# A change to a kernel

A Trainium2 kernel in raw Bass. Each change is traced through the code before it is run; then its result is given, and at the end why.

## The inputs

From the reference program:

~~~python
D_MODEL = 1024
BATCH = 1
SEQ = 256
DEPTH = 2
HEAD_DIM = 64
MIX_WIDTH = D_MODEL
N_HEADS_A = (MIX_WIDTH // 2) // (2 * HEAD_DIM)
DV_A = 2 * HEAD_DIM
N_HEADS_B = (MIX_WIDTH // 2) // HEAD_DIM
DILATED_PATTERNS = ((128, 1), (512, 4), (2048, 16))
N_HEADS_C = (MIX_WIDTH // 2) // HEAD_DIM
MOBA_BLOCK = 256
MOBA_TOPK = 3
MOBA_Q_CHUNK = 16
N_HEADS_D = (MIX_WIDTH // 2) // HEAD_DIM
FORGET_BIAS_INIT = 4.0
Q_BLOCK = 128
NUM_BUCKETS = 32
MAX_DISTANCE = 128
N_BIAS_HEADS = max(N_HEADS_A + N_HEADS_B, N_HEADS_C)
D_FF = -(-8 * D_MODEL // (3 * 256)) * 256
LN_EPS = 1e-5
DEEPNORM_ALPHA = (2 * DEPTH) ** 0.25
DEEPNORM_BETA = (8 * DEPTH) ** -0.25
ATTN_SCALE = HEAD_DIM ** -0.5
AB_SIZES = [N_HEADS_A * 2 * HEAD_DIM, N_HEADS_A * 2 * HEAD_DIM, N_HEADS_A * DV_A,
            N_HEADS_B * HEAD_DIM, N_HEADS_B * HEAD_DIM, N_HEADS_B * HEAD_DIM]
CD_SIZES = [N_HEADS_C * HEAD_DIM] * 3 + [N_HEADS_D * HEAD_DIM] * 3 + [N_HEADS_D]
IN_AB = sum(AB_SIZES)
def setup_inputs(seed=0):
    out = dict(first_inputs(seed))
    for name, value in second_inputs(seed + 1).items():
        if name != "x":
            out[name + "_2"] = value
    return out
def setup_inputs(seed=0):
    import zlib
    import numpy as np
    out = dict(_drawn_inputs(seed))
    spreads = {}
    factors = {'b_ada': 2.987,
     'diff_subln_g': 8.0,
     'forget_b': 24.696,
     'ssd_conv_b_2': 3.359,
     's5_a_re_2': 64.0,
     's5_b_re_2': 2.892,
     's5_b_im_2': 2.887,
     's5_c_re_2': 2.883,
     's5_c_im_2': 2.886,
     's5_b_glu_2': 8.0,
     'attn_q_norm_2': 8.0,
     'attn_k_norm_2': 8.0,
     'attn_rel_bias_2': 8.0,
     'pool_scale_2': 3.12}
    for name, (base, spread) in spreads.items():
        noise = np.random.default_rng([zlib.crc32(name.encode()), seed]).standard_normal(out[name].shape)
        drawn = base * np.exp(spread * noise) if base else spread * noise
        out[name] = jnp.asarray(drawn.astype(out[name].dtype))
    for name, factor in factors.items():
        out[name] = (out[name] * factor).astype(out[name].dtype)
    return out
~~~

## The kernel

This version passes the check below. Parts that the changes do not touch are left out, as marked.

~~~python
from contextlib import ExitStack
import numpy as np
import concourse.bass as bass
from concourse import mybir
F32 = mybir.dt.float32
F32R = mybir.dt.float32r
BF16 = mybir.dt.bfloat16
ACT = mybir.ActivationFunctionType
ALU = mybir.AluOpType
AX = mybir.AxisListType
P = 128
T = 256
# ... lines 13 to 68 left out
def build_program(nc, a, out):
    ctx = ExitStack()
    with ctx:
# ... lines 72 to 75 left out
        bank = [ctx.enter_context(nc.psum_tensor(f"bank{i}", [P, 512], F32)) for i in range(8)]
# ... lines 77 to 84 left out
        aH = sb("aH", [P, 2, T], F32R)
        aL = sb("aL", [P, 2, T], F32R)
        late = sb("late", [P, 10240])
        ident = sb("ident", [P, P])
# ... lines 89 to 220 left out
        sums = carve(small, 8, 4, 2)
# ... lines 222 to 263 left out
        SD = carve(late, 0, 2, 16, P)
        SO = carve(late, 4096, 2, 16, P)
        cosT = carve(late, 8192, 16, CHUNKS)
        sinT = carve(late, 9216, 16, CHUNKS)
        turn5 = carve(late, 8192, 2, 1024)
        CT0 = carve(mix, 8728, 2, 16, 32)
        SD3 = carve(mix, 6168, 2, 16, 32)
        sot = [carve(mix, 7192 + 512 * i, 16, 32) for i in range(2)]
        ML = gate1[:].rearrange("p a (n c) -> p (a n) c", c=P)
        lag = t32[:, 2:4, :].rearrange("p a (b c) -> p (a b) c", c=P)
        uR = t32[:, 4:8, :].rearrange("p a (n c) -> p (a n) c", c=CHUNKS)
        magT = carve(mix, 6168, 16, CHUNKS)
        s5a = [carve(mix, at, 2, 512) for at in (2048, 3072)]
        s5w = carve(mix, 5144, 2, 512)
        gl = carve(mix, 2048, 4, T)
        sig = carve(mix, 3072, 4, T)
        wglu = carve(mix, 7192, 4, 512)
        dskc = carve(small, 184, 4)
        bbin = carve(mix, 2048, 2, 16, 16)
        bb = carve(mix, 2560, 2, 16, 16)
        bbt = carve(mix, 3072, 2, 16, 16)
        tabt = carve(mix, 3584, 2, 16, 32)
        idq = small[:, 456:488]
        def power(k):
            return s5c[:, 3 + 2 * k, :], s5c[:, 4 + 2 * k, :]
        qn, kn = carve(mix, 1024, TT, 512), carve(mix, 3072, TT, 512)
        uTo = carve(mix, 8192, 4, T)
        pool_s = [carve(late, 1024 * i, 4, T) for i in range(3)]
        wpool = carve(late, 3072, 4, P)
        TRD, n_groups = {}, 0
        for name in TR:
            TRD[name] = n_groups
            n_groups += {"o_ab": 2, "o_cd": 0, "o_even": 0, "o_odd": 0}.get(name, 4)
        T32 = {"ab": 0, "cd": 2, "even": 4, "o_even": 6, "f2a": 10, "f1b": 14, "f2b": 18}
        T32_ODD = {"ab": 0, "ff0": 2, "cd": 6, "ff1": 8, "f1a": 12, "even": 16}
        NORMED = {"ff0": 0, "ff1": 1, "f1a": 2}
# ... lines 300 to 308 stand in the diff
        rowL = mix[0:64, SET + 2208:SET + 2336]
        def y_rows(m):
            return bank[2 + m // 2][:].rearrange("p (m j c) -> p m c j", m=2, j=CHUNK)[:, m % 2]
        def by_chunk(z):
            return z.rearrange("p (c j) -> p c j", j=CHUNK)
        def even_pe(pe, mm, cols_unit, part, rows_half, rows_last, narrow, row_bc, keep_busy, turn_tile):
            n0, u0, o0 = START["even"], PROJ["even"], START["o_even"]
            def unit(u):
                pe.wait_ge(proj_evac, u0 + u + EVAC0 - 2)
                cols_unit((n0 + u) % RING, n0 + u, bank[4 + u % 3], "even" if u == 0 else None)
            def gate_units(lo, hi):
                for u in (6, 7):
                    first, end = max(lo - 16 * (u - 6), 0), min(hi - 16 * (u - 6), 16)
                    if first >= end:
                        continue
                    if first == 0:
                        pe.wait_ge(proj_evac, u0 + u + EVAC0 - 2)
                    part((n0 + u) % RING, n0 + u, bank[4 + u % 3], False, first, end)
            def lags():
                for n in range(16):
                    m, q = n // 4, 32 * (n % 4)
                    for at, (lo, size) in enumerate(((0, 32), (32, 96))):
                        for ri in range(2):
                            rhs = CT0[:, ri, n, :] if at == 0 else SO[:, ri, n, 0:96]
                            last = mm(bank[7][q:q + 32, m * P + lo:m * P + lo + size], SD3[:, ri, n, :], rhs,
                                      start=(ri == 0), stop=(ri == 1))
                last.then_inc(ev("lag_mm"), 1)
            def turn_u(h):
                for i in range(8):
                    q = 32 * (i % 4)
                    for j in range(CHUNK):
                        src = by_chunk(uT[:, 2 * h + i // 4, :])[:, :, j]
                        last = mm(bank[7 - h][32 * j:32 * j + 32, CHUNKS * i:CHUNKS * i + CHUNKS], ident[:, q:q + 32], src,
                                  start=True, stop=True)
                last.then_inc(ev("u_mm"), 1)
            def decays(p):
# ... lines 345 to 353 stand in the diff
                if p >= 2:
                    pe.wait_ge(ev("y_read"), p - 1)
                for i in range(2):
                    w, c = W[:, p % 2, i, :], slice(P * p + HD * i, P * p + HD * i + HD)
                    dst = bank[p % 2][HD * i:HD * i + HD, T * (p // 2):T * (p // 2) + T]
                    mm(dst, xdt[:, 0, c], w[:, 0:T], start=True, stop=False, skip_group_check=True)
                    last = mm(dst[:, P:T], xdt[:, 1, c], w[:, T:3 * P], start=False, stop=True, skip_group_check=True)
                last.then_inc(ev("y_mm"), 1)
            def drives(h):
                for n in range(8):
                    for ri in range(2):
                        for q in range(0, P, 32):
                            last = mm(bank[6 + ri][q:q + 32, CHUNKS * n:CHUNKS * n + CHUNKS], SD[:, ri, 8 * h + n, q:q + 32],
                                      uR[:, 8 * h + n, :], start=True, stop=True)
                last.then_inc(ev("s5_drive"), 1)
            def variances(g):
                pe.wait_ge(ev("sq_ready"), g + 1)
                dst = bank[3][:, T * g:T * g + T]
                mm(dst, ones[:], zT[:, 2 * g, :], start=True, stop=False)
                mm(dst, ones[:], zT[:, 2 * g + 1, :], start=False, stop=True).then_inc(ev("var_mm"), 1)
            def local(h):
                for j in range(CHUNK):
                    for i in range(8):
                        q, at = 32 * (i % 4), (i // 4 * CHUNK + j) * CHUNKS
                        mm(bank[2 + h][q:q + 32, at:at + CHUNKS], ML[:, 8 * h + i, 32 * j:32 * j + 32], uR[:, 8 * h + i, :],
                           start=(j == 0 and i < 4), stop=False, skip_group_check=True)
            def states(h):
                pe.wait_ge(ev("s5_states"), h + 1)
                for j in range(CHUNK):
                    for ri in range(2):
                        for i in range(8):
                            q, at = 32 * (i % 4), (i // 4 * CHUNK + j) * CHUNKS
                            back = slice(CHUNKS * i, CHUNKS * i + CHUNKS - 1)
                            last = mm(bank[2 + h][q:q + 32, at + 1:at + CHUNKS], SO[:, ri, 8 * h + i, 32 * j:32 * j + 32],
                                      s5a[h][:, ri, back], start=False, stop=(ri == 1), skip_group_check=True)
                last.then_inc(ev("s5_out"), 1)
            def gates(k):
                pe.wait_ge(ev("gelu_done"), k + 1)
                for o in range(4):
                    last = mm(bank[6 + o // 2][:, (o % 2) * T:(o % 2) * T + T], wglu[:, k, o * P:o * P + P], gl[:, k, :],
                              start=(k == 0 and o % 2 == 0), stop=(k == 3), skip_group_check=True)
# ... lines 395 to 418 left out
            for tt in range(TT):
                for i, src in enumerate((cumT, dtT)):
                    at = 16 * tt + 8 * i
                    last = pe.transpose(bank[2][:, at:at + 8], src[:, tt * P:tt * P + P], ident[0:8, 0:8])
            last.then_inc(ev("dtc_tr"), 1)
            pe.wait_ge(ev("xbc_silu"), 2)
            for tt in range(TT):
                for c in range(4):
                    last = pe.transpose(bank[tt][:, c * P:c * P + P], xbcT[:, c, tt * P:tt * P + P], ident[:])
# ... lines 428 to 486 left out
        def even_act(act_e, A, step, split_py, row_copy, upper_part):
# ... lines 488 to 490 left out
            def first_tap(k):
                act_e.wait_ge(proj_evac, u0 + k + 1 + EVAC0)
                for c in (2 * k, 2 * k + 1):
                    last = A(xbcT[:, c, :], xpad[:, c, 0:T], ACT.Identity, scale=cols[:, C_CONVW + c:C_CONVW + c + 1],
# ... lines 495 to 500 left out
            def copy_u(h):
                act_e.wait_ge(ev("u_mm"), h + 1)
                A(uR[:, 8 * h:8 * h + 8, :], bank[7 - h][:].rearrange("p (n c) -> p n c", c=CHUNKS), ACT.Copy).then_inc(ev("u_turned"), 1)
            def decay(p):
# ... lines 505 to 507 left out
                for i in range(2):
                    h, b = 2 * p + i, bank[2 + p % 2]
                    A(W[:, p % 2, i, 0:T], b[:, T * i:T * i + T], ACT.Relu, scale=-1.0, bias=ccol[:, 0, h:h + 1])
                    last = A(W[:, p % 2, i, T:3 * P], b[:, T * i + P:T * i + T], ACT.Relu, scale=-1.0, bias=ccol[:, 1, h:h + 1])
                last.then_inc(ev("arg_done"), 1)
                act_e.wait_ge(ev("arg_done"), p + 1)
                A(W[:, p % 2], W[:, p % 2], ACT.Exp, scale=-1.0).then_inc(ev("dec_done"), 1)
            def silu_z(g):
                act_e.wait_ge(ev("z_scaled"), g + 1)
                z = zT[:, 2 * g:2 * g + 2, :]
                A(z, z, ACT.Silu).then_inc(ev("z_silu"), 1)
            def square(g):
                act_e.wait_ge(ev("gated"), g + 1)
                A(zT[:, 2 * g:2 * g + 2, :], t32[:, 2 * g:2 * g + 2, :], ACT.Square).then_inc(ev("sq_ready"), 1)
            def deviation(g):
                act_e.wait_ge(ev("var_mm"), g + 1)
                A(zT[:, 2 * g, :], bank[3][:, T * g:T * g + T], ACT.Ln, bias=eps_rms, scale=1.0 / 256).then_inc(ev("std_read"), 1)
                act_e.wait_ge(ev("std_read"), 2 * g + 1)
                A(zT[:, 2 * g, :], zT[:, 2 * g, :], ACT.Exp, scale=-0.5).then_inc(ev("std_read"), 1)
            def gelu(h):
                act_e.wait_ge(ev("s5_out"), h + 1)
                for m in (2 * h, 2 * h + 1):
                    A(by_chunk(gl[:, m, :]), y_rows(m), ACT.Gelu_apprx_tanh).then_inc(ev("gelu_done"), 1)
            used(0)
            row_copy("even")
            split_py(n0 + 3)
            first_tap(0)
            used(1)
            split_py(n0 + 4)
            first_tap(1)
            act_e.wait_ge(ev("dt_abs"), 1)
            step(A(sp8[0], sp8[0], ACT.Exp))
            A(sp8[0], sp8[0], ACT.Ln, bias=1.0).then_inc(ev("dt_ln"), 1)
            A(tri, upper[:], ACT.Exp).then_inc(ev("tri_ready"), 1)
            act_e.wait_ge(ev("lag_mm"), 1)
            A(lag[:, :, 32:P], bank[7][:].rearrange("p (m c) -> p m c", c=P)[:, :, 32:P], ACT.Copy).then_inc(ev("lag_ready"), 1)
            used(2)
            split_py(n0 + 5)
            first_tap(2)
            silu_x(0)
            used(3)
            split_py(n0 + 6)
# ... lines 550 to 556 stand in the diff
            silu_x(2)
            used(5)
            split_py(n0 + 8)
            silu_x(3)
            copy_u(0)
            decay(0)
            copy_u(1)
            act_e.wait_ge(ev("g_mm"), 2)
            A(G[:, 0, P:T], bank[0][:, P:T], ACT.Copy)
            A(G[:, 1, P:T], bank[1][:, P:T], ACT.Copy).then_inc(ev("g_mid"), 1)
            A(magT, s5c[:, 13, :].unsqueeze(2).to_broadcast([P, 16, CHUNKS]), ACT.Copy).then_inc(ev("mag_in"), 1)
            decay(1)
            used(6)
            split_py(n0 + 9)
            decay(2)
            decay(3)
            silu_z(0)
            silu_z(1)
            square(0)
            deviation(0)
            square(1)
            upper_part("o_even", 0)
            deviation(1)
            upper_part("o_even", 1)
            gelu(0)
            split_py(n0 + 10)
            split_py(o0 + 3)
            gelu(1)
            for o in range(4):
                act_e.wait_ge(ev("glu_mm"), o // 2 * 2 + 2)
                A(sig[:, o, :], bank[6 + o // 2][:, (o % 2) * T:(o % 2) * T + T], ACT.Sigmoid, bias=cols[:, C_GLUB + o:C_GLUB + o + 1])\
                    .then_inc(ev("sig_done"), 1)
                if o == 2:
                    upper_part("o_even", 2)
            upper_part("o_even", 3)
            split_py(o0 + 4)
        def even_dve(dve, step, split_py, lower_part):
            TTn, TS, STT = dve.tensor_tensor, dve.tensor_scalar, dve.scalar_tensor_tensor
            n0, u0, o0 = START["even"], PROJ["even"], START["o_even"]
            by_row = rowR[:].unsqueeze(1).to_broadcast([P, 2, T])
# ... lines 597 to 616 left out
            def decay_product(p):
                dve.wait_ge(ev("dec_done"), p + 1)
                g = G[:, p // 2, :].unsqueeze(1).to_broadcast([P, 2, 384])
# ... lines 620 to 690 left out
            dve.tensor_tensor_scan(cumT, ones[0:8, 0:1].to_broadcast([8, T]), sp8[2], 0.0, ALU.mult, ALU.add)\
# ... lines 692 to 700 left out
            TTn(cumL, cumT, cumH.bitcast(F32), ALU.subtract).then_inc(ev("dt_cum"), 1)
# ... lines 702 to 708 left out
            for tt in range(TT):
                last = TTn(xdt[:, tt, :].rearrange("p (h d) -> p h d", d=HD), bank[tt][:].rearrange("p (h d) -> p h d", d=HD),
                           ccol[:, tt, 8:16].unsqueeze(2).to_broadcast([P, 8, HD]), ALU.mult)
# ... lines 712 to 762 left out
        def odd_pe(pe, mm, toks_unit, cols_unit, part, rows_half, row_bc, pair_scores, pair_turn, pair_values, turn_tile):
# ... lines 764 to 766 left out
            def turned(i, src, j, b):
                pe.wait_ge(ev("qk_norm"), i + 1)
                for c in (2 * j, 2 * j + 1):
                    for tt in range(TT):
                        at = (c % 2) * T + tt * P
                        last = pe.transpose(bank[b][:, at:at + P], src[:, tt, c * P:c * P + P], ident[:])
# ... lines 773 to 785 left out
            rows_of = ((aH, aL, 0), (hH, hL, 6), (hH, hL, 0), (hH, hL, 2))
# ... lines 787 to 843 left out
        def odd_act(act_e, A, step, split_py, row_copy, pair_probs, pair_copy, pair_out, pair_direct):
# ... lines 845 to 847 left out
            def evacuate(u, dst, j):
                used(u)
                for tt in range(TT):
                    last = A(dst[:, tt, UC * j:UC * j + UC], bank[u % 2 if u < 6 else u - 4][:, tt * UC:tt * UC + UC], ACT.Copy, scale=rstd[:, tt:tt + 1])
                last.then_inc(proj_evac, 1)
            def deviation(i):
                act_e.wait_ge(ev("qk_var"), i + 1)
                A(qstd[:, i, :], qstat[:, i, :], ACT.Sqrt, bias=eps_rms, scale=1.0 / HD).then_inc(ev("qk_std"), 1)
            def q_copy(j, b):
                act_e.wait_ge(ev("qk_tr"), 2 * j + 1)
                dst = qT[:, 2 * j:2 * j + 2, :].rearrange("p a (b t) -> p (a b) t", t=P)
                A(dst, backwards(bank[b][:]), ACT.Copy, scale=cols[:, C_QN:C_QN + 1]).then_inc(ev("q_done"), 1)
# ... lines 860 to 878 left out
            for g, c in enumerate((2, 3, 6, 7)):
                last = A(t32[:, c, :], bank[6 + g // 2][:, (g % 2) * T:(g % 2) * T + T], ACT.Copy,
                         scale=cols[:, C_PSCALE + g:C_PSCALE + g + 1])
            step(last)
            A(aH[:], t32[:, 2:4, :], ACT.Copy).then_inc(th_ready, 1)
# ... lines 884 to 892 left out
            A(hH[:, 6:8, :], t32[:, 6:8, :], ACT.Copy).then_inc(th_ready, 1)
            pair_probs("odd", 2)
            act_e.wait_ge(o_done, G0 + 1)
            A(hH[:, 0, :], t32[:, 0, :], ACT.Copy)
# ... lines 897 to 905 left out
        def odd_dve(dve, step, split_py, pair_maxima, pair_normalise, lower_parked, lower_direct):
            TTn, TS = dve.tensor_tensor, dve.tensor_scalar
            n0, o0, first = START["odd"], START["o_odd"], 4 * TR["o_odd"]
            def evacuate_u(u):
                dve.wait_ge(unit_used, n0 + u + USED0 + 1)
                src = bank[2 + u][:].rearrange("p (a t) -> p a t", a=2)
                TTn(uTo[:, 2 * u:2 * u + 2, :], src, rowR[:].unsqueeze(1).to_broadcast([P, 2, T]), ALU.mult)\
# ... lines 913 to 918 left out
            def head_norm(i, z, j):
                dve.wait_ge(ev("qk_std"), i + 1)
                step(dve.reciprocal(qstat[:, i, :], qstd[:, i, :]))
                for tt in range(TT):
                    zh = z[:, tt, UC * j:UC * j + UC].rearrange("p (h d) -> p h d", d=HD)
                    last = TTn(zh, zh, qstat[:, i, 4 * tt:4 * tt + 4].unsqueeze(2).to_broadcast([P, 4, HD]), ALU.mult)
# ... lines 925 to 953 left out
            TTn(aL[:], t32[:, 2:4, :], aH[:].bitcast(F32), ALU.subtract).then_inc(tl_ready, 1)
# ... lines 955 to 992 left out
        def _(sp):
# ... lines 994 to 1040 left out
            sp.dma_start(ident[:], a["k_ident"]).then_inc(ev("first_in"), 16)
# ... lines 1042 to 1069 left out
        def _(pool):
# ... lines 1071 to 1116 left out
            load(dsk, a["ssd_d_2"].to_broadcast([P, 8]), ev("narrow_in"))
            load(poolc[:], a["k_pool"].to_broadcast([P, 64]), ev("narrow_in"))
            def load_ln(l, n):
                pool.dma_start(lnv[:, 0, :], a["ln_g"][l, n:n + 1, :].to_broadcast([P, D])).then_inc(ln_loaded, 16)
                pool.dma_start(lnv[:, 1, :], a["ln_b"][l, n:n + 1, :].to_broadcast([P, D])).then_inc(ln_loaded, 16)
# ... lines 1122 to 1160 left out
            for q in range(4):
                r = slice(32 * q, 32 * q + 32)
                step(pool.tensor_copy(idq[r, :], ident[r, r]))
# ... lines 1164 to 1178 left out
            while k < CHUNKS // 2:
                def times(dst, lo, hi, n):
                    turned = tuple(t[:, :, hi:hi + 1].to_broadcast([P, 16, n]) for t in (cosT, sinT))
# ... lines 1182 to 1188 left out
            f5 = tuple(s5c[:, n, :].unsqueeze(2).to_broadcast([P, 16, 16]) for n in (2, 3))
            complex_mul((bb[:, 0], bb[:, 1]), (bbin[:, 0], bbin[:, 1]), f5, (bbt[:, 0], bbt[:, 1]))
            for j in range(CHUNK):
                k = CHUNK - 1 - j
                pr, pi = (z.unsqueeze(2).to_broadcast([P, 16, 16]) for z in power(k)) if k else (None, None)
# ... lines 1194 to 1208 left out
            for k in range(1, CHUNK + 1):
                pr, pi = (z.unsqueeze(2).to_broadcast([P, 16, 32]) for z in power(k))
# ... lines 1211 to 1238 left out
        def _(act_e):
            step = Chain(act_e, a_step)
            A = act_e.activation
            def split(slot, n, turn):
# ... lines 1243 to 1246 left out
                A(wH[:, slot, :], raw[:, slot, :], ACT.Copy).then_inc(hi_ready, 1)
            def split_py(n):
                split(n % RING, n, n // RING + 1)
            def ada_evac(slot, cnt, gdst=None, cdst=None, b=None):
                act_e.wait_ge(ada_mm[slot], cnt + 2)
                if gdst is not None:
                    A(gdst, bank[b or 7][:], ACT.Copy, bias=1.0).then_inc(ada_out[slot], 1)
                else:
                    A(cdst, bank[b or (0, 3)[slot]][:, 0:4], ACT.Copy).then_inc(ada_out[slot], 1)
            def upper_part(name, g):
# ... lines 1257 to 1260 left out
                A(hH[:, 2 * g:2 * g + 2, :], t32[:, 2 * g:2 * g + 2, :], ACT.Copy).then_inc(th_ready, 1)
            def pair_probs(name, p):
                for m in range(2):
                    act_e.wait_ge(s_max, 2 * (PAIR0[name] + p) + m + 1)
                    for tt, (lo, hi) in enumerate(((0, 128), (128, 384))):
                        last = A(sW[:, m, lo:hi], sW[:, m, lo:hi], ACT.Exp, scale=-1.0, bias=mx[:, m, tt:tt + 1],
                                 accum_out=sums[:, m, tt:tt + 1])
                    last.then_inc(e_ready, 1)
            def pair_copy(name, p, b0, b1):
# ... lines 1270 to 1273 left out
                if shared_values(name, p):
                    A(w0[:, 0:384], bank[b0][:, 0:384], ACT.Copy).then_inc(pT_copied, 1)
                    return
                A(w0[:, 0:512], bank[b0][:], ACT.Copy).then_inc(pT_copied, 1)
                act_e.wait_ge(pT_ready, copies(name, p) + 2)
                A(w1[:, 0:T], bank[b1][:, 0:T], ACT.Copy).then_inc(pT_copied, 1)
            def pair_out(name, p, b):
                act_e.wait_ge(o_ready, PAIR0[name] + p + 1)
                if shared_values(name, p):
                    for tt in range(TT):
                        last = A(nat[:, tt, P * p:P * p + P], bank[b][:, P * tt:P * tt + P], ACT.Copy, scale=rs[:, 2 * (p % 2), tt:tt + 1])
                    last.then_inc(o_done, 1)
                else:
                    A(blocks(t32[:, PARKED[name][p], :]), backwards(bank[b][:, 0:T]), ACT.Copy).then_inc(o_done, 1)
            def pair_direct(name, p, c, b):
                act_e.wait_ge(o_ready, PAIR0[name] + p + 1)
                return A(blocks(hH[:, c, :]), backwards(bank[b][:, 0:T]), ACT.Copy)
            def transposed(name, scale=None, offset=0.0, groups=4, direct=False):
                for g in range(groups):
                    if not direct:
                        if g % 2 == 0:
                            act_e.wait_ge(tr_done, TRD[name] + g + 2)
                            for c in (2 * g + 2, 2 * g + 3):
                                last = A(t32[:, c, :], bank[TURN_BANK[name][1 + g]][:, (c % 2) * T:(c % 2) * T + T], ACT.Identity,
                                         scale=scale(c), bias=offset(c) if offset else 0.0)
# ... lines 1299 to 1303 left out
                    for c in (2 * g, 2 * g + 1):
                        last = A(blocks(hH[:, c, :]), order(bank[TURN_BANK[name][g]][:, (c % 2) * T:(c % 2) * T + T]), ACT.Copy,
                                 scale=scale(c) if scale else 1.0)
                    last.then_inc(th_ready, 1)
            def mixer(name, o, l):
                n0, G0 = START[name], PAIR0[name]
                def evacuate(it, u):
                    act_e.wait_ge(unit_used, n0 + 3 * it + u + USED0 + 1)
                    src = bank[4 + u][:].rearrange("p (a t) -> p a t", a=2)
                    if u == 0:
                        dst = qT[:, 2 * it:2 * it + 2, :].rearrange("p a (b t) -> p (a b) t", t=P)
                        A(dst, backwards(bank[4 + u][:]), ACT.Copy, scale=ATTN_SCALE).then_inc(proj_evac, 1)
                    elif u == 1:
                        A(kT[:, 2 * it:2 * it + 2, :], src, ACT.Copy).then_inc(proj_evac, 1)
                    else:
                        A(v[:, :, UC * it:UC * it + UC], src, ACT.Copy).then_inc(proj_evac, 1)
                def upper_turned(g):
                    act_e.wait_ge(tr_done, TRD[o] + g + 1)
                    for c in (2 * g, 2 * g + 1):
                        last = A(blocks(hH[:, c, :] if g else aH[:, c, :]), backwards(bank[O_BANK[g]][:, (c % 2) * T:(c % 2) * T + T]), ACT.Copy,
                                 scale=cols[:, C_SUBLN:C_SUBLN + 1])
                    last.then_inc(th_ready, 1)
                def upper_parked(c, size, whole):
                    at = PARKED[name][c]
                    last = A(hH[:, c:c + size, :], t32[:, at:at + size, :], ACT.Copy)
                    if whole:
                        last.then_inc(th_ready, 1)
                def ada_done(slot, cnt, b):
                    if slot == 0:
                        half, m = (cnt - 2) % 2, (cnt - 2) // 2 % 2
                        ada_evac(0, cnt, gdst=gate1[:, m, 512 * half:512 * half + 512], b=b)
                    else:
                        ada_evac(1, cnt, cdst=adaC[:, 0, 4 * cnt + 8:4 * cnt + 12], b=b)
                evacuate(0, 0)
                split_py(n0 + 3)
                evacuate(0, 1)
                split_py(n0 + 4)
                for s in range(STEPS):
                    p = s // 2
                    if s % 2 == 0:
                        if p >= 1:
                            pair_copy(name, p - 1, 2, 3)
                        if l == 0 and s == 12:
                            upper_turned(0)
                            act_e.wait_ge(unit_used, n0 + 11 + USED0 + 1)
                            upper_turned(1)
                            evacuate(3, 2)
                        pair_probs(name, p)
                    elif p >= 1:
                        pair_out(name, p - 1, 3)
                    if s in ADA_DONE[l] and s < 12:
                        ada_done(*ADA_DONE[l][s], 7)
                    if l == 1 and s == 0:
                        act_e.wait_ge(ev("x_done"), 4)
                    elif l == 1 and s == 2:
                        step(A(s5c[:, 6, :], colC[:, 32:48], ACT.Exp))
                        A(small[0:8, 175:176], a8[:, 2:3], ACT.Exp).then_inc(ev("s5_dt"), 1)
                        act_e.wait_ge(ev("fd_abs"), 1)
                        step(A(F8[0], F8[0], ACT.Exp))
# ... lines 1363 to 1369 stand in the diff
                        act_e.wait_ge(ev("s5_angle"), 1)
                        A(s5c[:, 4, :], s5c[:, 7, :], ACT.Exp).then_inc(ev("s5_sin"), 1)
                    if l == 0 and s == 10:
                        act_e.wait_ge(ev("sub_part"), 1)
                        A(hstd[:, 0, 0:8], hstat[:, 0, 0:8], ACT.Sqrt, bias=eps_ln, scale=1.0 / P).then_inc(ev("sub_part"), 1)
                    if s % 4 != 1 and s < 12:
                        u = 3 * (s // 4) + (2, None, 3, 4)[s % 4]
                        evacuate(u // 3, u % 3)
                        split_py(n0 + u + 3)
                if l == 0:
                    ada_done(*ADA_DONE[0][12], 7)
                else:
                    act_e.wait_ge(unit_used, n0 + 11 + USED0 + 1)
                    act_e.wait_ge(o_done, G0 + 4)
                    upper_parked(0, 2, True)
                if l == 1:
                    evacuate(3, 2)
                    upper_parked(2, 2, True)
                act_e.wait_ge(o_done, G0 + 5)
                upper_parked(4, 1, False)
                pair_direct(name, 5, 5, 3).then_inc(th_ready, 1)
                split_py(n0 + 14)
                if l == 0:
                    ada_done(*ADA_DONE[l][13], 2)
                pair_copy(name, 6, 2, 3)
                split_py(n0 + 15)
                pair_probs(name, 7)
                pair_direct(name, 6, 6, 3).then_inc(oh_ready, 1)
                split_py(n0 + 16)
                pair_copy(name, 7, 2, 3)
                pair_direct(name, 7, 7, 3).then_inc(th_ready, 1)
                sqrt_table()
            def ffn(name, with_ada=False):
                n0, f = START[name], 11 * FFN[name]
                def silu(i, tt):
# ... lines 1405 to 1410 left out
                    A(sil[:, tt, :], bank[gu_bank(name, i, tt)][:, 0:UC], ACT.Silu, scale=rstd[:, tt:tt + 1] if name in RFFN else 1.0)\
                        .then_inc(sil_done, 1)
                def hidden(i, dst):
                    act_e.wait_ge(act_tr, i + (f + 1))
                    A(dst, bank[ACT_BANK][:].rearrange("p (a t) -> p a t", a=2), ACT.Copy).then_inc(act_hi, 1)
# ... lines 1416 to 1420 left out
                hidden(0, aH[:])
                if name == "ff1":
                    A(s5c[:, 9, :], s5c[:, 8, :], ACT.Sin, scale=0.5).then_inc(ev("s5_sin"), 1)
                    A(s5c[:, 1, :], s5c[:, 8, :], ACT.Sin).then_inc(ev("s5_sin"), 1)
                def body(i, drive=None):
# ... lines 1426 to 1436 left out
                    hidden(i, aH[:])
# ... lines 1438 to 1481 left out
            def output_weights():
                for ri in range(2):
                    act_e.wait_ge(ev("s5_tr"), ri + 1)
                    A(CT0[:, ri], bank[7][:].rearrange("p (n c) -> p n c", n=16), ACT.Copy, scale=(1.0, -1.0)[ri])\
                        .then_inc(ev("s5_bc"), 1)
                act_e.wait_ge(ev("sd_ready"), 1)
                for ri in range(2):
                    last = A(SD3[:, ri], SD[:, ri, :, 96:P], ACT.Copy)
                last.then_inc(ev("sd3"), 1)
            def drive_weights(r):
# ... lines 1492 to 1494 left out
                A(SD[:, r // 4, at:at + 4, :], bank[7][:].rearrange("p (n c) -> p n c", c=P), ACT.Copy)\
# ... lines 1496 to 1501 left out
            def normed_piece(name, e, tt, half):
                g = 2 * tt + half
                act_e.wait_ge(tr_done, TRD[name] + g + 1)
                for k in range(4):
                    c = 4 * half + k
                    last = A(tF[:, c, tt * P:tt * P + P], bank[TURN_BANK[name][g]][:, k * P:k * P + P], ACT.Identity,
                             scale=lnS[:, e, c:c + 1], bias=lnS[:, e, 8 + c:9 + c])
# ... lines 1509 to 1511 left out
            def upper_piece(tt, half):
                c, t = slice(4 * half, 4 * half + 4), slice(tt * P, tt * P + P)
                A(hH[:, c, t], tF[:, c, t], ACT.Copy).then_inc(th_ready, 1)
# ... lines 1515 to 1536 left out
            def square(name, tt):
# ... lines 1538 to 1541 left out
                step(A(junk, x[:, tt, :], ACT.Square, scale=1.0 / 32.0, accum_out=xss[:, tt:tt + 1]))
                A(std[:, tt:tt + 1], xss[:, tt:tt + 1], ACT.Sqrt, bias=eps_rms).then_inc(ssq_ready, 1)
            def rms_turned(name, scale, direct):
                square(name, 0)
                split_py(START[name] + 1)
                transposed(name, scale, direct=direct)
                square(name, 1)
                split_py(START[name] + 2)
            def row_copy(name):
                act_e.wait_ge(row_mm, ROW[name] + 1)
                A(rowR[:], bank[7][:, T:2 * T], ACT.Copy).then_inc(row_ready, 1)
# ... lines 1553 to 1590 left out
            for l, (p, o, f) in enumerate((("ab", "o_ab", "ff0"), ("cd", "o_cd", "ff1"))):
# ... lines 1592 to 1598 left out
                if l == 0:
# ... lines 1600 to 1602 left out
                    A(adaC[:, 1, 16:32], bank[1][:, 0:16], ACT.Copy).then_inc(ada_out[1], 1)
# ... lines 1604 to 1625 left out
        def _(dve):
# ... lines 1627 to 1685 left out
            def transposed(name, scale=None, offset=None, whole=True, groups=4, direct=False):
                r, base = TR[name], TRD[name]
                if direct:
                    for g in range(groups):
                        dve.wait_ge(th_ready, 4 * r + g + 1)
                        for c in (2 * g, 2 * g + 1):
                            src, upper_c = bank[TURN_BANK[name][g]][:, (c % 2) * T:(c % 2) * T + T], hH[:, c, :].bitcast(F32)
                            if scale:
                                last = STT(hL[:, c, :], src, scale(c), upper_c, ALU.mult, ALU.subtract)
# ... lines 1695 to 1700 left out
                for g in range(groups):
# ... lines 1702 to 1705 left out
                    for c in (2 * g, 2 * g + 1):
                        src, dst = bank[TURN_BANK[name][g]][:, (c % 2) * T:(c % 2) * T + T], t32[:, c, :]
                        sc = scale(c) if scale else None
# ... lines 1709 to 1718 left out
            def pair_maxima(name, p, banks):
# ... lines 1720 to 1723 left out
                for m, (_, _, _, _, b, _) in enumerate(HEADS[name][2 * p:2 * p + 2]):
# ... lines 1725 to 1728 left out
                    for tt, (lo, hi, bb) in enumerate(((0, 128, b0), (128, 384, b1))):
                        last = dve.tensor_tensor_reduce(out=sW[:, m, lo:hi], in0=bank[banks[m]][:, lo:hi], in1=bb,
                                                        scale=-1.0, scalar=3.0e38, op0=ALU.add, op1=ALU.min,
# ... lines 1732 to 1751 left out
            def mixer(name, o, l):
                n0, G0 = START[name], PAIR0[name]
                def lower_turned(g):
                    dve.wait_ge(th_ready, 4 * TR[o] + g + 1)
                    for c in (2 * g, 2 * g + 1):
                        high, low = (hH[:, c, :], hL[:, c, :]) if g else (aH[:, c, :], aL[:, c, :])
# ... lines 1758 to 1763 left out
                def forget(s):
# ... lines 1765 to 1772 left out
                    elif s == 3:
                        dve.wait_ge(ev("fd_ln"), 1)
                        step(STT(F8[2], F8[1], 0.0, F8[0], ALU.max, ALU.add))
                        dve.tensor_tensor_scan(F8[3], ones[0:8, 0:1].to_broadcast([8, T]), F8[2], 0.0, ALU.mult, ALU.subtract)\
# ... lines 1777 to 1779 left out
                    elif s == 5:
                        dve.wait_ge(ev("forget_hi"), 1)
                        TTn(F8L[:, 0:128], F8[3][:, 0:128], F8H[:, 0:128].bitcast(F32), ALU.subtract)
                        TTn(F8L[:, 128:384], F8[3], F8H[:, 128:384].bitcast(F32), ALU.subtract).then_inc(ev("forget_lo"), 1)
                split_py(n0 + 3)
                dve.wait_ge(toep_in, (16, 32)[l])
                for s in range(STEPS):
# ... lines 1787 to 1800 left out
                    elif l == 0 and s == 11:
                        dve.wait_ge(ev("sub_part"), 2)
                        step(dve.reciprocal(hstd[:, 1, 0:8], hstd[:, 0, 0:8]))
                        for tt in range(TT):
                            v4 = nat[:, tt, 0:512].rearrange("p (h d) -> p h d", d=P)
                            last = TTn(v4, v4, hstd[:, 1, 4 * tt:4 * tt + 4].unsqueeze(2).to_broadcast([P, 4, P]), ALU.mult)
# ... lines 1807 to 1845 left out
            def ffn(name, with_ada=False):
# ... lines 1847 to 1866 left out
                hidden(0, aH[:], aL[:])
                def body(i, after=None):
# ... lines 1869 to 1875 left out
                    hidden(i, aH[:], aL[:])
# ... lines 1877 to 1978 left out
            def rms_piece(name, tt, half, gain):
                g, c, t = 2 * tt + half, slice(4 * half, 4 * half + 4), slice(tt * P, tt * P + P)
                dve.wait_ge(tr_done, TRD[name] + g + 1)
                by = cols[:, gain + 4 * half:gain + 4 * half + 4].unsqueeze(2).to_broadcast([P, 4, P])
# ... lines 1983 to 2000 left out
            def row_scale(name, tt):
                dve.wait_ge(ssq_ready, 2 * RMS[name] + tt + 1)
                last = dve.reciprocal(rstd[:, tt:tt + 1], std[:, tt:tt + 1])
                if name in ROW:
                    step(last)
                    last = TS(diag[:, tt, :], ident[:], rstd[:, tt:tt + 1], None, ALU.mult)
                last.then_inc(diag_ready, 1)
            def rms_turned(name, scale, direct):
                transposed(name, scale, direct=direct, whole=False)
# ... lines 2010 to 2028 left out
            dve.tensor_copy(toepE[:, 0:128], relrow[:, 256:257].to_broadcast([8, 128]))
            step(dve.memset(toepE[:, 383:384], 0.0))
            dve.tensor_copy(toepE[:, 128:383], relrow[:, 255:0:-1]).then_inc(ev("toep_rows"), 1)
            dve.tensor_tensor_reduce(out=lamrow[:, 0:64], in0=lamrow[:, 0:64], in1=lamrow[:, 64:128], scale=1.0,
                                     scalar=0.0, op0=ALU.mult, op1=ALU.add, accum_out=lam[0:1, 0:1])
            dve.tensor_tensor_reduce(out=lamrow[:, 128:192], in0=lamrow[:, 128:192], in1=lamrow[:, 192:256], scale=1.0,
# ... lines 2035 to 2039 left out
            dve.tensor_copy(rowC[32:48, :].rearrange("n (g p) -> n g p", g=2), dt2.unsqueeze(2).to_broadcast([16, 2, HD]))\
# ... lines 2041 to 2154 left out
        def _(pe):
# ... lines 2156 to 2165 left out
            def cols_unit(slot, n, dst, name=None):
                H, L = unit_in(slot, n)
                for ft, k in by_pairs() if name else by_halves():
# ... lines 2169 to 2171 left out
                    for i, (w, h) in enumerate(((wh, hH), (wh, hL), (wl, hH))):
                        last = mm(dst[:, ft * T:ft * T + T], w, h[:, k, :], start=opens(name, ft, k, i),
                                  stop=(k == KC - 1 and i == 2), skip_group_check=True)
                last.then_inc(unit_used, 1)
            def toks_unit(slot, n, dst, name=None):
                H, L = unit_in(slot, n)
                for tt, k in by_pairs() if name else by_halves():
# ... lines 2179 to 2181 left out
                    for i, (h, w) in enumerate(((hh, H), (hh, L), (hl, H))):
                        last = mm(dst[:, tt * UC:tt * UC + UC], h, w[:, k, :], start=opens(name, tt, k, i),
                                  stop=(k == KC - 1 and i == 2), skip_group_check=True)
                last.then_inc(unit_used, 1)
            def part(slot, n, dst, tokens, lo, hi, name=None):
# ... lines 2187 to 2189 left out
                for half, k in (by_pairs() if name else by_halves())[lo:hi]:
# ... lines 2191 to 2197 left out
                    for i, (w, z) in enumerate(pairs):
                        last = mm(dst[:, out_c], w, z, start=opens(name, half, k, i), stop=(k == KC - 1 and i == 2), skip_group_check=True)
                if hi == 2 * KC:
                    last.then_inc(unit_used, 1)
            def rows_half(slot, H, L, k0, tt, start, stop, name=None, sides=(0, 1)):
                wh, wl = (w[:, slot, :].rearrange("p (k c) -> p k c", k=2) for w in (wH, wL))
                for h in sides:
                    for k in range(2):
                        c = slice(512 * h, 512 * h + 512)
                        ah, al = (z[:, k0 + k, tt * P:tt * P + P] for z in (H, L))
                        for i, (s, w) in enumerate(((ah, wh), (ah, wl), (al, wh))):
                            last = mm(bank[SUM_BANK[name][2 * tt + h] if name else 2 * tt + h][:], s, w[:, k, c], start=(start and k == 0 and i == 0),
                                      stop=(stop and k == 1 and i == 2), skip_group_check=True)
# ... lines 2211 to 2239 left out
            def keep_busy(b, count):
                for _ in range(count):
                    mm(bank[b][:], zeros[:, 0:128], zeros[:, 128:640], start=True, stop=True, skip_group_check=True)
            def turn_tile(name, tt):
# ... lines 2244 to 2247 left out
                for k in range(KC):
# ... lines 2249 to 2254 left out
                    last = pe.transpose(bank[TURN_BANK[name][b]][:, at:at + P], x[:, tt, k * P:k * P + P], ident[:])
                    if k % 4 == 3 if name in FFN else tt and k % 2:
                        last.then_inc(tr_done, 1)
            def transposed(name):
                busy = BUSY[name] if name in BUSY else (0, 0)
                if name in ("ab", "cd"):
                    keep_busy(TURN_BANK[name][0], busy[0])
                    turn_tile(name, 0)
                if name == "cd":
                    held_columns()
                turn_tile(name, 1)
                keep_busy(BUSY_BANK[name], busy[1])
                if name == "cd":
                    pe.wait_ge(ada_out[1], 12)
            def held_columns():
                for j, acc in enumerate(late_acc):
                    pe.wait_ge(ada_step[1], 8 * j + 88)
                    for u in range(4):
                        last = mm(bank[1][:, 4 * j + u:4 * j + u + 1], acc[:, u * P:u * P + P], ones_col, start=True, stop=True)
                    last.then_inc(ada_mm[1], 1)
            def row_bc(name):
                pe.wait_ge(diag_ready, 2 * RMS[name] + 2)
                for tt in range(TT):
                    last = mm(bank[7][:, T + tt * P:T + tt * P + P], ones[:], diag[:, tt, :], start=True, stop=True)
                last.then_inc(row_mm, 1)
            def split_ready(name):
                pe.wait_ge(tl_ready, 4 * TR[name] + 4)
            def narrow(which):
                pe.wait_ge(ev("narrow_in"), 64)
                for k in range(KC):
                    q = 32 * (k % 4)
                    last = mm(bank[7][q:q + 8, 0:T], wsmall[:, which, k, :], t32[:, k, :], start=(k < 4), stop=(k >= 4))
                return last
            def pair_scores(name, p, banks, forget=False):
                heads = HEADS[name][2 * p:2 * p + 2]
# ... lines 2290 to 2298 stand in the diff
                        at = slice(0, P) if lo == 0 else slice(P, T)
                        last = mm(bank[b][:, lo:hi], q[:, at], k[:, 0:keys], start=not forget, stop=True, skip_group_check=True)
                last.then_inc(s_ready, 1)
            def pair_turn(name, p, b0, b1):
                G = PAIR0[name] + p
                pe.wait_ge(p_ready, G + 1)
                if p >= 1:
                    pe.wait_ge(o_done, G)
                if shared_values(name, p):
                    for i in range(3):
                        last = pe.transpose(bank[b0][:, i * P:i * P + P], sW[:, 0, i * P:i * P + P], ident[:])
                    last.then_inc(pT_ready, 1)
                    return
                for m in range(2):
                    for i in range(2):
                        last = pe.transpose(bank[b0][:, T * m + i * P:T * m + i * P + P], sW[:, m, i * P:i * P + P], ident[:])
                last.then_inc(pT_ready, 1)
                for m in range(2):
                    last = pe.transpose(bank[b1][:, m * P:m * P + P], sW[:, m, T:T + P], ident[:])
                last.then_inc(pT_ready, 1)
            def pair_values(name, p, b):
                pe.wait_ge(pT_copied, copies(name, p + 1))
                heads, (w0, w1), oz = HEADS[name][2 * p:2 * p + 2], pW[name], bank[b]
                if shared_values(name, p):
                    c = slice(heads[0][2], heads[0][2] + P)
                    mm(oz[:, 0:P], w0[:, 0:P], v[:, 0, c], start=True, stop=True)
                    mm(oz[:, P:T], w0[:, P:T], v[:, 0, c], start=True, stop=False)
                    mm(oz[:, P:T], w0[:, T:T + P], v[:, 1, c], start=False, stop=True).then_inc(o_ready, 1)
                    return
                for m, (_, _, vc, _, _, _) in enumerate(heads):
                    mm(oz[HD * m:HD * m + HD, 0:T], v[:, 0, vc:vc + HD], w0[:, T * m:T * m + T], start=True, stop=False, skip_group_check=True)
                for m, (_, _, vc, _, _, _) in enumerate(heads):
                    last = mm(oz[HD * m:HD * m + HD, P:T], v[:, 1, vc:vc + HD], w1[:, P * m:P * m + P], start=False, stop=True, skip_group_check=True)
                last.then_inc(o_ready, 1)
            def mixer(name, o, l):
# ... lines 2334 to 2356 left out
                def turn_o(g):
                    pe.wait_ge(ev("sub_part"), 3)
                    for tt in range(TT):
                        for k in (2 * g, 2 * g + 1):
                            at = (k % 2) * T + tt * P
                            last = pe.transpose(bank[O_BANK[g]][:, at:at + P], nat[:, tt, k * P:k * P + P], ident[:])
                    last.then_inc(tr_done, 1)
                def out_half(u, tt, sides=(0, 1)):
# ... lines 2365 to 2368 left out
                    high, low = (aH, aL) if l == 0 and u == 0 else (hH, hL)
# ... lines 2370 to 2426 left out
            def ffn(name, after=None, with_ada=False):
                n0, f, ready = START[name], 11 * FFN[name], 4 * TR[name]
                def half_unit(slot, half, tt, lo_second=None, i=0):
                    H, L = (w[:, slot, :].rearrange("p (k c) -> p k c", k=4) for w in (wH, wL))
                    for k in range(4):
# ... lines 2432 to 2434 left out
                        for j, (h, w) in enumerate(((hH[:, c, t], H), (hH[:, c, t], L), (hL[:, c, t], H))):
                            last = mm(bank[gu_bank(name, i, tt)][:], h, w[:, k, :], start=(half == 0 and k == 0 and j == 0),
                                      stop=(half == 1 and k == 3 and j == 2), skip_group_check=True)
# ... lines 2438 to 2441 left out
                def turn_act(i):
                    pe.wait_ge(act_mul, i * 2 + (2 * f + 2))
                    for tt in range(TT):
                        for ft in range(2):
                            last = pe.transpose(bank[ACT_BANK][:, ft * T + tt * P:ft * T + tt * P + P], act[:, tt, ft * P:ft * P + P], ident[:])
# ... lines 2447 to 2465 left out
                def tiles_apart():
# ... lines 2467 to 2477 left out
                    rows_unit((n + 2) % RING, n + 2, aH, aL, 0, True)
                    turn_act(1)
                def body(i, first=False, weights=(None, None, None)):
# ... lines 2481 to 2486 left out
                    rows_unit((n0 + 4) % RING, n + 2, aH, aL, 0, first)
# ... lines 2488 to 2542 left out
                rows_half(a_slot, aH, aL, 0, 0, False, False, None, (0,))
# ... lines 2544 to 2546 left out
                rows_half(a_slot, aH, aL, 0, 0, False, False, None, (1,))
                if name != "ff1":
                    rows_half(a_slot, aH, aL, 0, 1, False, False, None, (0,))
# ... lines 2550 to 2555 left out
                if name == "ff1":
                    rows_half(a_slot, aH, aL, 0, 1, False, False, None, (0,))
                rows_half(a_slot, aH, aL, 0, 1, False, False, None, (1,)).then_inc(unit_used, 1)
# ... lines 2559 to 2564 left out
            def output_weights(i):
# ... lines 2566 to 2569 left out
                for m in range(4):
                    last = pe.transpose(bank[7][:, m * P:m * P + P], Cpad[:, i, m, :], ident[:])
                last.then_inc(ev("s5_tr"), 1)
            def drive_weights(r):
# ... lines 2574 to 2578 left out
                for i in range(4):
                    f = 4 * r + i
                    last = pe.transpose(bank[7][:, i * P:i * P + P], SD[:, f // 16, f % 16, :], ident[:])
# ... lines 2582 to 2589 left out
            pe.transpose(bank[0][:, 0:8], rows_c, ident[0:8, 0:8]).then_inc(ev("c_cols"), 1)
# ... lines 2591 to 2597 left out
            pe.transpose(bank[2][:, 0:NCOL], rows, ident[0:NCOL, 0:NCOL])
            pe.transpose(bank[2][:, 176:240], rowL, ident[0:64, 0:64])
            pe.transpose(bank[2][:, 128:176], rowC, ident[0:48, 0:48]).then_inc(ev("cols_tr"), 1)
# ... lines 2601 to 2638 left out
~~~

## The check

Each version is built for the chip and then run in the instruction-level simulator with its race detector on. The run must end, and the outputs must be finite and agree with the reference within bounds. A version can fail by a data race, a semaphore race, a deadlock, NaN or inf, wrong values, a read of memory that it has not written, or a refusal by the build. The simulator fills memory that was never written with NaN and refuses most reads of bytes that still belong to an earlier tile. The race detector takes semaphore waits and drains, with what follows from them, as order. Queue order serves between TensorE's matmuls and transposes, except in the row-tile case below; on another engine it does not order a compute instruction's write after an earlier compute instruction's read, whatever the distance. It also counts as data races, when nothing orders them, two engines on one PSUM bank and 32-partition quadrant, reads included; two matmuls from different row tiles of one tiling mode into one bank and quadrant; and two Pool instructions in which different Q7 cores both read or both write the same 16 partitions, the cores being counted from each operand's start partition. A wait on an engine's compute instruction covers its earlier compute instructions. Most reads of SBUF or PSUM bytes last written under another tensor's name are refused, padding included.

## Change 1, to the kernel above

~~~diff
--- before.py
+++ after.py
@@ -300,9 +300,11 @@
         LN_TR = {0: "ff0", 1: "cd", 2: "ff1", 3: "f1a"}
         XPART = {n: i for i, n in enumerate(["even", "f2a", "f1b", "odd", "f2b"])}
         F8 = [late[0:8, 5632 + T * i:5632 + T * i + T] for i in range(4)]
-        F8H, F8L = (z[0:8].rearrange("p a t -> p (a t)")[:, 0:384] for z in (aH, aL))
-        head_pick = aH[0:8, 1, 128:136]
-        cumH, cumL = aH[0:8, 0, :], aL[0:8, 0, :]
+        F8HL = aH[0:40].rearrange("p a t -> p (a t)")[:, 0:384]
+        F8H, F8L = F8HL[0:8], F8HL[32:40]
+        head_pick = aH[0:40, 1, 128:136]
+        cumHL = aH[0:40, 0, :]
+        cumH, cumL = cumHL[0:8], cumHL[32:40]
         sq8 = [carve(late, 5632 + 512 * i, TT, 256) for i in range(2)]
         qstat, qstd = carve(small, 72, 4, 8), carve(small, 104, 4, 8)
         rows_c = mix[0:8, SET + 2080:SET + 2208]
@@ -345,9 +347,8 @@
                 if p >= 2:
                     pe.wait_ge(ev("arg_done"), p - 1)
                 for i in range(2):
-                    dst, pick = bank[2 + p % 2][:, T * i:T * i + T], head_pick[:, 2 * p + i:2 * p + i + 1].to_broadcast([8, P])
-                    mm(dst, pick, cumH, start=True, stop=False)
-                    last = mm(dst, pick, cumL, start=False, stop=True)
+                    dst, pick = bank[2 + p % 2][:, T * i:T * i + T], head_pick[:, 2 * p + i:2 * p + i + 1].to_broadcast([40, P])
+                    last = mm(dst, pick, cumHL, start=True, stop=True)
                 last.then_inc(ev("bc_ready"), 1)
             def y_pair(p):
                 pe.wait_ge(ev("w_done"), p + 1)
@@ -550,7 +551,8 @@
             first_tap(3)
             silu_x(1)
             act_e.wait_ge(ev("dt_cum"), 1)
-            A(head_pick, ident[0:8, 0:8], ACT.Copy)
+            A(head_pick[0:32], ident[0:32, 0:8], ACT.Copy)
+            A(head_pick[32:40], ident[32:40, 32:40], ACT.Copy)
             A(cumH, cumT, ACT.Copy).then_inc(ev("dt_cum"), 1)
             used(4)
             split_py(n0 + 7)
@@ -1363,7 +1365,8 @@
                         A(F8[0], F8[0], ACT.Ln, bias=1.0).then_inc(ev("fd_ln"), 1)
                     elif l == 1 and s == 4:
                         act_e.wait_ge(ev("fd_cum"), 1)
-                        A(head_pick, ident[0:8, 0:8], ACT.Copy, scale=-1.0)
+                        A(head_pick[0:32], ident[0:32, 0:8], ACT.Copy, scale=-1.0)
+                        A(head_pick[32:40], ident[32:40, 32:40], ACT.Copy, scale=-1.0)
                         A(F8H[:, 0:128], F8[3][:, 0:128], ACT.Copy)
                         A(F8H[:, 128:384], F8[3], ACT.Copy).then_inc(ev("forget_hi"), 1)
                     elif l == 1 and s == 6:
@@ -2290,9 +2293,8 @@
                 if forget:
                     for (_, _, _, _, _, oc), b in zip(heads, banks):
                         h = (oc - 512) // HD
-                        pick = head_pick[:, h:h + 1].to_broadcast([8, P])
-                        mm(bank[b][:, 0:384], pick, F8H, start=True, stop=False, skip_group_check=True)
-                        mm(bank[b][:, 0:384], pick, F8L, start=False, stop=False, skip_group_check=True)
+                        pick = head_pick[:, h:h + 1].to_broadcast([40, P])
+                        mm(bank[b][:, 0:384], pick, F8HL, start=True, stop=False, skip_group_check=True)
                 for lo, hi, keys in ((0, 128, P), (128, 384, T)):
                     for (tile, base, _, _, _, _), b in zip(heads, banks):
                         q, k = qT[base:base + HD, tile, :], kT[base:base + HD, tile, :]
~~~

### Trace

1. Hunks in the diff's order.
 - Names: `F8HL = aH[0:40]` flattened to columns 0:384. F8H and cumH stay on partitions 0:8 of aH. F8L and cumL move from aL[0:8] to aH[32:40]. head_pick grows to 40 partitions at `aH[0:40, 1, 128:136]`.
 - `decays(p)`: two matmuls of 8 rows become one of 40 rows into bank[2 + p % 2]; semaphore bc_ready is unchanged.
 - ACT before cumH in the even block: one copy of head_pick becomes two, rows 0:32 and rows 32:40; dt_cum is unchanged.
 - ACT in the mixer at l == 1, s == 4: the same split with scale -1.0; forget_hi is unchanged.
 - `pair_scores`: two forget matmuls of 8 rows per head become one of 40 rows into bank[b], columns 0:384; s_ready is unchanged.

2. Names and overlap. The flat free size of aH is 512. F8HL takes 0:384, and head_pick is half 1, columns 128:136, flat 384:392, so they do not overlap. cumHL is half 0, flat 0:256, also disjoint from head_pick. No tensor is added, so space is unchanged.

3. Do the unused rows 8:32 put NaN into the sum? The stationary operand there is ident[8:32, 0:8], because `A(head_pick[0:32], ident[0:32, 0:8], ACT.Copy)` writes all 32 rows: rows 0:8 are the unit matrix and rows 8:32 are zeros. Rows 32:40 take ident[32:40, 32:40], a unit matrix. Product for head h: 1 * hi[h] + 0 * rows 8:32 + 1 * lo[h]. Rows 8:32 of the moving operand must be finite and written under the name aH. The feed-forward writes `hidden(0, aH[:])` and `hidden(i, aH[:])` over all partitions of aH before the second mixer and again before the even block. Those are finite activations, so 0 times them is 0. The values agree with the former hi + lo sum, and the scale of -1.0 negates both halves as before.

4. DVE writes. `TTn(cumL, cumT, cumH.bitcast(F32), ALU.subtract)` has both inputs from aH or cumT at rows 0:8 and its output now starts at partition 32. `TTn(F8L[:, 0:128], F8[3][:, 0:128], F8H[:, 0:128].bitcast(F32), ...)` is alike. The two SBUF inputs keep one start quadrant, as the Trainium skill's page on VectorE wants; its held() rule counts an output in another quadrant as an ordinary case that only delays the start. The element type F32R is that of aL too. ACT copies keep source and destination on the same start partition, 0 or 32.

5. Could DVE now overwrite aH rows 32:40 while PE still reads them for the preceding feed-forward? ACT writes aH rows 0:8 for cumH after its own ordering behind those reads, and DVE's subtraction reads cumH, so it follows ACT's dt_cum or forget_hi increment: `dve.wait_ge(ev("forget_hi"), 1)` is printed. The even wait sits in lines 692 to 700, left out, but the subtraction had to read cumH already. The new reach inherits that order. PE's read follows forget_lo or the second dt_cum, which DVE raises last; a wait there covers the earlier ACT copies through the chain.

6. Decays, p = 0, 1, 2, 3. Destinations: p = 0 bank 2, halves 0:256 and 256:512; p = 1 bank 3; p = 2 bank 2 again and p = 3 bank 3 again behind `pe.wait_ge(ev("arg_done"), p - 1)`, values 1 and 2. Each half is a single matmul with start and stop, so the second start, which clears the bank's bits, harms no open accumulation. The 40-row operand starts at partition 0, and the two matmuls of a bank are on the same row tile. The neighbours printed in these banks are narrower transposes with an 8-row source, and 128-row matmuls such as `local` and `variances`; none has rows starting at 64. This place closes.

7. `pair_scores` with forget. Scores take `qT[base:base + HD, tile, :]` with HD = 64, so a 64-row operand. HEADS is left out, but 16 heads of 64 rows fill qT's eight 128-partition tiles: `dst = qT[:, 2 * it:2 * it + 2, :]` fills all partitions, so heads sit at base 0 and at base 64. A pair maps its two heads to two different banks through `zip(heads, banks)`, which is how base 0 and base 64 avoid sharing a bank.

8. Is the forget matmul on the same row tile as the scores that follow it? A 40-row operand does not fit one 32-row strip; starting at partition 0 it needs rows 0:64. Its stationary operand has 128 columns (`to_broadcast([40, P])`), so it is a 64-row by 128-column tile at row 0. The score matmul has 64 rows and 128 columns (`q[:, at]`), the same mode, at row 0 or 64. Formerly the forget matmuls had 8 rows, a 32-row mode, differing from the score's mode.

9. Trace of one forget pair, base 0 in banks[0] and base 64 in banks[1]:
 - forget, head 0: rows 0:64 into banks[0], columns 0:384.
 - forget, head 1: rows 0:64 into banks[1], columns 0:384.
 - scores lo = 0, head 0: rows 0:64 into banks[0], columns 0:128; same row tile, queue order suffices.
 - scores lo = 0, head 1: rows 64:128 into banks[1], columns 0:128; another row tile of the same mode, same bank, all four quadrants.
 - scores lo = 128, head 1: rows 64:128 into banks[1], columns 128:384; the same again.
 Between the forget of head 1 and its first score there is only one other matmul and no wait. The Trainium skill's PSUM page says different row tiles may not access one bank at the same time and that software must order them, and reports PSUM_COLLISION or wrong sums otherwise. The check states that queue order does not serve across row tiles and counts this pair as a data race. The suspicion does not close. It happens for every forget pair holding a head at base 64.

10. Remaining: accumulation bits. Forget has start=True over columns 0:384 and the scores have `start=not forget`, so both score pieces accumulate; the numbers would be right if ordered. Semaphore counts are the same as before: bc_ready, s_ready, dt_cum and forget_hi each keep their single increment.

11. Weighing. Zero rows, aliasing, DVE order and values close. What remains is in `pair_scores`: a 64-row tile at row 0 followed without a wait by a 64-row tile at row 64 into the same bank. It rests on 40 rows being placed as a 64-row tile, which the array's 32 and 64-row groupings suggest. It recurs on every schedule, in the second mixer, ahead of the even block. The forecast is a data race in PSUM.

Verdict before the run: it fails with a data race (chance of passing: 17 in 100).

### Result

The version failed with a data race.

~~~text
PsumBankConflict: PSUM bank conflict (core 0): PE WRITE(bank1) and the earlier PE WRITE(bank1) both use PSUM bank 1, partitions 0-31, and nothing orders them: the earlier instruction is PE instruction #2234 and engine PE is only synchronized with PE instructions through #2214. PSUM collision: two Tensor Engine matmuls from different row tiles (stationary operands at SBUF partitions 0 and 64, tiling mode 64x128) write the same PSUM bank quadrant (partitions 0-127 and 0-127) without ordering. The PE array runs different row tiles of one tiling mode concurrently; on trn2 this is NRT error 1004 (PSUM_COLLISION) at 4 or more fp32 columns per matmul and silently wrong sums at 1-2 columns.
Prior Instruction I-7007 :  PE Matmult out=[dt.float32@bank1_set:[[512, 128], [1, 384]]] in=[dt.float32r@s_aH_set:[[512, 40], [1, 384]], dt.float32r@s_aH_set+385:[[512, 40], [0, 128]]] start_tensor_calc=True stop_tensor_calc=False tile_size=(64, 128) tile_position=(0, 0) 
Current Instruction I-7009 :  PE Matmult out=[dt.float32@bank1_set:[[512, 128], [1, 128]]] in=[dt.float32@s_mix_set+666624:[[10368, 64], [1, 128]], dt.float32@s_mix_set+664576:[[10368, 64], [1, 128]]] start_tensor_calc=False stop_tensor_calc=True tile_size=(64, 128) tile_position=(64, 0) 
~~~

## Trying a fix

Step 9 found this fault. The prior I-7007 is head 1's forget matmul, 40 rows at `tile_position=(0, 0)`; the current I-7009 is its first score at `(64, 0)`. Both are 64x128 in bank1. `pair_scores` needs another mode: 128 rows, with zero picks beyond row 40.

~~~diff
--- before.py
+++ after.py
@@ -301,7 +301,7 @@
         XPART = {n: i for i, n in enumerate(["even", "f2a", "f1b", "odd", "f2b"])}
         F8 = [late[0:8, 5632 + T * i:5632 + T * i + T] for i in range(4)]
-        F8HL = aH[0:40].rearrange("p a t -> p (a t)")[:, 0:384]
+        F8HL = aH[:].rearrange("p a t -> p (a t)")[:, 0:384]
         F8H, F8L = F8HL[0:8], F8HL[32:40]
-        head_pick = aH[0:40, 1, 128:136]
+        head_pick = aH[:, 1, 128:136]
         cumHL = aH[0:40, 0, :]
         cumH, cumL = cumHL[0:8], cumHL[32:40]
@@ -348,5 +348,5 @@
                     pe.wait_ge(ev("arg_done"), p - 1)
                 for i in range(2):
-                    dst, pick = bank[2 + p % 2][:, T * i:T * i + T], head_pick[:, 2 * p + i:2 * p + i + 1].to_broadcast([40, P])
+                    dst, pick = bank[2 + p % 2][:, T * i:T * i + T], head_pick[0:40, 2 * p + i:2 * p + i + 1].to_broadcast([40, P])
                     last = mm(dst, pick, cumHL, start=True, stop=True)
                 last.then_inc(ev("bc_ready"), 1)
@@ -1367,5 +1367,6 @@
                         act_e.wait_ge(ev("fd_cum"), 1)
                         A(head_pick[0:32], ident[0:32, 0:8], ACT.Copy, scale=-1.0)
-                        A(head_pick[32:40], ident[32:40, 32:40], ACT.Copy, scale=-1.0)
+                        A(head_pick[32:64], ident[32:64, 32:40], ACT.Copy, scale=-1.0)
+                        A(head_pick[64:P], ident[64:P, 0:8], ACT.Copy, scale=-1.0)
                         A(F8H[:, 0:128], F8[3][:, 0:128], ACT.Copy)
                         A(F8H[:, 128:384], F8[3], ACT.Copy).then_inc(ev("forget_hi"), 1)
@@ -2294,5 +2295,5 @@
                     for (_, _, _, _, _, oc), b in zip(heads, banks):
                         h = (oc - 512) // HD
-                        pick = head_pick[:, h:h + 1].to_broadcast([40, P])
+                        pick = head_pick[:, h:h + 1].to_broadcast([P, P])
                         mm(bank[b][:, 0:384], pick, F8HL, start=True, stop=False, skip_group_check=True)
                 for lo, hi, keys in ((0, 128, P), (128, 384, T)):
~~~

A 128-row forget matmul has no second row tile in its mode, so it no longer pairs with the score at row 64. Rows 40:128 multiply finite activations by zeros from `ident`. Semaphore counts and space stay. The risks are an unprinted ordering of the wider accesses to `aH`, and a row-tile fault in the even block that the first failure hid, where `decays` keeps 40 rows. Both look small. Chance of passing: 83 in 100.

The patched version passed the check.

The pass confirms that a forget matmul of 128 rows is no row tile of the scores' mode, and that `aH` rows 8:128 are written and finite there. It was not run on a chip. The patch cures the fault and adds no wait. Another mode was one cure and not a need: a wait for the forget matmul ahead of its scores would also have ordered the two. With the patch, the change's single matmul per head stays, for one more ACT copy. `decays` keeps its 40-row tile at row 0, and no printed neighbour in its banks starts at row 64.

## Why change 1 failed

The rule speaks of two row tiles of one tiling mode that write one PSUM bank and quadrant: queue order does not order them, as the check states. In the passing kernel the forget matmuls had 8 rows, a 32-row mode, while the scores' was a 64-row mode, so the rule did not apply. A chip is exposed to it, since nothing keeps the two apart: the Trainium skill's PSUM page reports error 1004 at 4 or more fp32 columns per matmul, and the first score piece writes 128.

The trace in hindsight. Steps 8 and 9 decided it, and both hold. Step 8's placing of 40 rows was an inference, and so was step 7's base 64, since HEADS is left out; the message confirms both. Step 10 is wrong that dt_cum keeps a "single increment": ACT raises it after cumH and DVE again after cumL, though the change leaves those increments alone. ACT also waits for dt_cum at 1 before it writes cumH, so the increment after cumL is at least the third in all, and step 5's "second dt_cum" is wrong as a count. Step 5's "DVE raises last; a wait there covers the earlier ACT copies" rests on left-out waits. Step 3's finite rows 8:32 rested on earlier writes of `aH`; the patched version's pass supports that, and the like for rows 40:128 in the second mixer, in the simulator.

To carry over. When a change alters the row count of a matmul that shares a PSUM bank with others, work out its row-tile size and start again and compare them with its neighbours in that bank: 40 rows became a 64-row tile at row 0 beside a 64-row tile at row 64. It is a fault where the mode is the same, the row tiles differ, the two write a common quadrant of the bank, and nothing but queue order stands between them.
